# A change to a kernel

A Trainium2 kernel in raw Bass. Each change is traced through the code before it is run; then its result is given, and at the end why.

## The inputs

From the reference program:

~~~python
D_MODEL = 1024
BATCH = 1
SEQ = 128
DEPTH = 2
DEC_BATCH = 1
DEC_SEQ = 512
PAST_LEN = 128
GRID_W = 64
MIX_W = D_MODEL
N_HEADS = 4
QK_DIM = 64
V_DIM = 2 * QK_DIM
ATTN_W = N_HEADS * V_DIM
F_GROUPS = 4
F_CH = (MIX_W - ATTN_W) // F_GROUPS
FOURIER_W = F_GROUPS * F_CH
QK_W = N_HEADS * 2 * QK_DIM
IN_W = 2 * QK_W + ATTN_W + FOURIER_W
ROPE_THETA = 10000.0
Q_BLOCK = 128
D_FF = 2816
N_EXPERTS = 8
TOP_K = 2
D_FF_E = 1024
N_DENSE = (DEPTH + 1) // 2
N_MOE = DEPTH // 2
N_MOD = 6
EPS = 1e-6
kernel_name = "hybrid_diffattn_fnet_prefix_dit_step"
_drawn_inputs = setup_inputs
def setup_inputs(seed: int = 0) -> dict:
    key = jax.random.key(seed)
    ks = jax.random.split(key, 24)
    D = D_MODEL
    def nrm(k, shape, s):
        return jax.random.normal(k, shape, jnp.float32) * s
    return {
        "x_prompt": nrm(ks[0], (BATCH, SEQ, D), 1.0),
        "x_sample": nrm(ks[1], (DEC_BATCH, DEC_SEQ, D), 1.0),
        "cache_k": nrm(ks[2], (DEC_BATCH, DEPTH, PAST_LEN, N_HEADS, 2, QK_DIM), 1.0),
        "cache_v": nrm(ks[3], (DEC_BATCH, DEPTH, PAST_LEN, N_HEADS, V_DIM), 1.0),
        "c": nrm(ks[4], (DEC_BATCH, D), 1.0),
        "c_ctx": nrm(ks[5], (D,), 1.0),
        "g_attn_pre": 1.0 + nrm(ks[6], (DEPTH, D), 0.05),
        "g_attn_post": 1.0 + nrm(ks[7], (DEPTH, D), 0.05),
        "g_ffn_pre": 1.0 + nrm(ks[8], (DEPTH, D), 0.05),
        "g_ffn_post": 1.0 + nrm(ks[9], (DEPTH, D), 0.05),
        "w_ada": nrm(ks[10], (DEPTH, D, N_MOD * D), 0.5 * D ** -0.5),
        "b_ada": nrm(ks[11], (DEPTH, N_MOD * D), 0.01),
        "w_in": nrm(ks[12], (DEPTH, D, IN_W), D ** -0.5),
        "lam_params": nrm(ks[13], (DEPTH, 4, QK_DIM), 0.1),
        "g_subln": 1.0 + nrm(ks[14], (DEPTH, V_DIM), 0.05),
        "w_fnet": nrm(ks[15], (DEPTH, F_GROUPS, F_CH, F_CH), F_CH ** -0.5),
        "w_out": nrm(ks[16], (DEPTH, MIX_W, D), MIX_W ** -0.5),
        "w_gate": nrm(ks[17], (N_DENSE, D, D_FF), D ** -0.5),
        "w_up": nrm(ks[18], (N_DENSE, D, D_FF), D ** -0.5),
        "w_down": nrm(ks[19], (N_DENSE, D_FF, D), D_FF ** -0.5),
        "w_router": nrm(ks[20], (N_MOE, D, N_EXPERTS), D ** -0.5),
        "e_gate": nrm(ks[21], (N_MOE, N_EXPERTS, D, D_FF_E), D ** -0.5),
        "e_up": nrm(ks[22], (N_MOE, N_EXPERTS, D, D_FF_E), D ** -0.5),
        "e_down": nrm(ks[23], (N_MOE, N_EXPERTS, D_FF_E, D), D_FF_E ** -0.5),
    }
def setup_inputs(seed=0):
    import zlib
    import numpy as np
    out = dict(_drawn_inputs(seed))
    spreads = {}
    factors = {}
    for name, (base, spread) in spreads.items():
        noise = np.random.default_rng([zlib.crc32(name.encode()), seed]).standard_normal(out[name].shape)
        drawn = base * np.exp(spread * noise) if base else spread * noise
        out[name] = __import__('jax').numpy.asarray(drawn.astype(out[name].dtype))
    for name, factor in factors.items():
        out[name] = (out[name] * factor).astype(out[name].dtype)
    return out
~~~

## The kernel

This version passes the check below. Parts that the changes do not touch are left out, as marked.

~~~python
import itertools
import math
from contextlib import ExitStack
import numpy as np
import concourse.bass as bass
from concourse import mybir
from concourse.alu_op_type import AluOpType as ALU
F32 = mybir.dt.float32
F32R = mybir.dt.float32r
U32 = mybir.dt.uint32
I32 = mybir.dt.int32
ACT = mybir.ActivationFunctionType
AX = mybir.AxisListType
D = 1024
KC = D // 128
L = 2
T_LAT, T_CTX, PAST = 512, 128, 128
T = T_LAT + T_CTX
NT = T // 128
H, QK, V = 4, 64, 128
# ... lines 21 to 37 left out
SCALE = QK ** -0.5
HALF = T // 2
BANK = 512
# ... lines 41 to 76 left out
        self.total = [0] * 8
# ... lines 78 to 89 left out
        before, k = self.total[b], self.per.get(b, 0) if self.i is not None else 0
# ... lines 91 to 93 left out
def build(nc, dram, out):
# ... lines 95 to 101 left out
    with ExitStack() as ctx:
        def sem(name):
            return ctx.enter_context(nc.semaphore(name))
# ... lines 105 to 107 left out
        def sb(name, shape, dt=F32):
            off = top[0]
            top[0] += (int(np.prod(shape[1:])) * 4 + 31) // 32 * 32
            return at(name, shape, dt, off)
# ... lines 112 to 121 left out
        o_all = at("o_all", [128, NT, H * V], F32, act_off + half_kc)
        probs = at("probs", [128, 2, 2, T], F32, act_off + 3 * half_kc)
        o_norm = at("o_norm", [128, NT, H * V], F32, act_off + 2 * half_kc)
# ... lines 125 to 132 left out
        qT = at("qT", [128, H, T], F32, m_off + 10240)
        kT = at("kT", [128, H, T + PAST], F32, m_off + 20480)
        vt = at("vt", [128, NT + 1, H * V], F32, m_off + 32768)
        rope_t = at("rope_t", [128, T_LAT], F32, m_off + 45056)
        aT = at("aT", [128, 2, T], F32, m_off + 45056)
        q_low = at("q_low", [128, H, T], F32R, m_off + 10240)
        k_low = at("k_low", [128, H, T + PAST], F32R, m_off + 20480)
# ... lines 140 to 165 left out
        c_high = at("c_high", [128, H, PAST], F32R, gate_off + 6144)
        NCONST = 4 * 128 + 2 * T_LAT + 8 + SLOTS + 128 + NT + 2 + 2
        const_off = top[0]
        consts = sb("consts", [128, NCONST])
        ident, rot, c128, s128 = (consts[:, 128 * i:128 * (i + 1)] for i in range(4))
        cos_r, sin_r = consts[:, 512:512 + T_LAT], consts[:, 512 + T_LAT:512 + 2 * T_LAT]
        iota8 = consts[:, 512 + 2 * T_LAT:512 + 2 * T_LAT + 8]
        iota_s = consts[:, 520 + 2 * T_LAT:520 + 2 * T_LAT + SLOTS]
        tri = consts[:, 520 + 2 * T_LAT + SLOTS:520 + 2 * T_LAT + SLOTS + 128]
# ... lines 175 to 185 left out
        ssq = sb("ssq", [128, L * 40])
        msq = sb("msq", [128, L * 40])
        rstd = sb("rstd", [128, L * 40])
        part = sb("part", [128, L, NT])
        mhalf = sb("mhalf", [128, 20])
        lamt = sb("lamt", [64, L, 4])
        lam2 = sb("lam2", [64, L, 2])
# ... lines 193 to 199 stand in the diff
        sfar = sb("sfar", [128, NT * H])
        o_junk = at("o_junk", [128, V], F32, act_off + 8192)
        gcol = sb("gcol", [128, KC, 2])
        w_rt = sb("w_rt", [128, KC, E])
        rt_h = sb("rt_h", [128, KC, E], F32R)
        rt_l = sb("rt_l", [128, KC, E], F32R)
        cond = at("cond", [128, KC, 32], F32, top[0])
# ... lines 207 to 219 left out
        both = sb("both", [128, NT, E])
# ... lines 221 to 226 left out
        total = sb("total", [128, E])
# ... lines 228 to 240 left out
        hn_d = nc.dram_tensor("hn_d", (T + SLOTS, D), F32, kind="Internal").ap()
        sum_d = nc.dram_tensor("sum_d", (T + SLOTS, D), F32, kind="Internal").ap()
        list_d = nc.dram_tensor("list_d", (128 * COLS_T, 2), F32, kind="Internal").ap()
        assert top[0] <= nc.sbuf_usable_end, top[0]
        ps = ctx.enter_context(nc.psum_tensor("ps", [128, 8 * BANK], F32))
        def bank(b, lo, hi):
# ... lines 247 to 254 stand in the diff
            n = w_slot(unit_no["in", l, 5])
            return tuple(w[n][:, :].rearrange("p (h n) -> p h n", h=H) for w in (wh, wl))
        def gate_up(b, up):
            return ps[:, b * BANK:(b + 2) * BANK].rearrange("p (a n) -> p a n", a=2)[:, :, up * COLS:(up + 1) * COLS]
        raw_landed = [sem(f"raw_landed{s}") for s in range(RING)]
        wh_ready, wl_ready = sem("wh_ready"), sem("wl_ready")
        sums_used = sem("sums_used")
        bank_full = [sem(f"bank_full{b}") for b in range(8)]
        bank_free = [sem(f"bank_free{b}") for b in range(8)]
# ... lines 264 to 276 left out
        nmax_ready, a_ready = sem("nmax_ready"), sem("a_ready")
# ... lines 278 to 309 left out
        def in_time(mx, g):
            return mx[:, 4 + g, 0:T_LAT].rearrange("p (n a) -> p a n", a=2)
        def named(p):
            return p if isinstance(p, int) else "more"
        fills = Fills()
        block = ctx.enter_context(nc.Block())
        @block.tensor
        def _(pe):
            mm = nc.tensor.matmul
            def fill(key, b):
                before = fills.next(key, b)
                if not (isinstance(before, int) and before == 0):
                    pe.wait_ge(bank_free[b], before)
            def all_read():
                for b in range(8):
                    if fills.total[b]:
                        pe.wait_ge(bank_free[b], fills.total[b])
# ... lines 327 to 335 left out
            def ada(n, b=7):
# ... lines 337 to 344 left out
                last.then_inc(bank_full[b], 1)
            def ada_turn(n, b=7):
# ... lines 347 to 353 left out
                last.then_inc(bank_full[b], 1)
            def turn_norm(l, kind, product):
                all_read()
                m = 2 * l + (kind == "pre_f")
                def turn(c):
                    b = 4 + 2 * (c % 2)
                    fill(("turn", m, c), b)
                    for t in range(NT):
                        if c == 0:
                            pe.wait_ge(z_ready, NT * m + t + 1)
                        last = nc.tensor.transpose(bank(b, t * 128, (t + 1) * 128), z[:, t, c * 128:(c + 1) * 128], ident)
                    last.then_inc(bank_full[b], 1)
# ... lines 366 to 372 left out
                pe.wait_ge(bank_free[4], fills.total[4])
                pe.wait_ge(bank_free[6], fills.total[6])
            def first_products(n, keys):
                def product(k):
                    if k == 0:
                        pe.wait_ge(wl_ready, split_no[n] + 1)
                        fill(keys[0], 0)
                        fill(keys[1], 2)
                    for j, b in ((0, 0), (1, 2)):
# ... lines 382 to 384 left out
                        if k == KC - 1:
                            last.then_inc(bank_full[b], 1)
                return product
            def router_products(k):
                if k == 0:
                    fill(("router",), 0)
                for w, xp in ((rt_h, hn_h), (rt_l, hn_h), (rt_h, hn_l)):
                    for j in range(2):
                        last = mm(bank(j, 0, HALF)[0:E], w[:, k, :], xp[:, k, j * HALF:(j + 1) * HALF],
                                  start=(k == 0 and w is rt_h and xp is hn_h), stop=(k == KC - 1 and xp is hn_l))
                if k == KC - 1:
                    last.then_inc(bank_full[0], 1)
            def proj_in(l):
                for u in range(1, 6):
                    n = unit_no["in", l, u]
                    pe.wait_ge(wl_ready, split_no[n] + 1)
                    for j in range(2):
                        c = 2 * u + j
                        b = 2 * (c % 4)
                        fill(("in", l, c), b)
                        three([bank(b, 0, HALF), bank(b + 1, 0, HALF)],
                              lambda w, k, j=j: w[:, k * COLS + j * 128:k * COLS + j * 128 + 128],
                              [(0, HALF), (HALF, T)], w_slot(n), range(KC)).then_inc(bank_full[b], 1)
                all_read()
                for c in range(2 * H):
                    pe.wait_ge(q_out if c % 2 == 0 else k_out, H * l + c // 2 + 1)
                    fill(("rot", l, c), c)
                    mm(bank(c, 0, T_LAT), rot, (qT if c % 2 == 0 else kT)[:, c // 2, 0:T_LAT],
                       start=True, stop=True).then_inc(bank_full[c], 1)
                for u in range(6, 8):
                    n = unit_no["in", l, u]
                    pe.wait_ge(wl_ready, split_no[n] + 1)
                    for t in range(NT):
                        b = (5 * (u - 6) + t) % 8
                        fill(("val", l, u - 6, t), b)
                        for k in range(KC):
                            for i, (xp, w) in enumerate(((hn_h, wh), (hn_h, wl), (hn_l, wh))):
                                last = mm(bank(b, 0, COLS), xp[:, k, t * 128:(t + 1) * 128],
                                          w[w_slot(n)][:, k * COLS:(k + 1) * COLS],
                                          start=(k == 0 and i == 0), stop=(k == KC - 1 and i == 2))
                        last.then_inc(bank_full[b], 1)
                all_read()
            def attention(l):
                pe.wait_ge(v_out, 2 * NT * (l + 1))
                pe.wait_ge(cache_landed, 32 * (l + 1))
                steps = [(h, t) for h in range(H) for t in range(NT)]
                def scores(s):
                    h, t = steps[s]
                    pe.wait_ge(rope_ready, 2 * H * l + 2 * h + 2)
# ... lines 434 to 442 stand in the diff
                        keys = ((c_high, k_low, c_high), (kh, k_low, kh))[1 - cached]
                        n_k = PAST if cached else T_LAT
# ... lines 445 to 482 stand in the diff
                    pe.wait_ge(params_landed, 96)
                for i, m in enumerate((c128, s128)):
                    b = (0, 7)[i]
                    fill(("m12", l, i), b)
                    mm(bank(b, 0, 512), m, w_fn[:, :], start=True, stop=True).then_inc(bank_full[b], 1)
            def fourier(l):
                pe.wait_ge(m12_ready, 2 * (l + 1))
                pe.wait_ge(fold_ready, 2 * (l + 1))
                for g2 in range(2):
                    for t in range(NT):
                        b = 2 + (NT * g2 + t) % 6
                        fill(("z", l, t, g2), b)
                        for g in (2 * g2, 2 * g2 + 1):
                            src = fT[:, g, T_LAT:T] if t == 4 else fold[:, g, t // 2, t % 2 * 128:(t % 2 + 1) * 128]
                            last = mm(bank(b, 256 * (g % 2), 256 * (g % 2) + 256), src,
                                      m12[:, g, :, :].rearrange("p a e -> p (a e)"), start=True, stop=True)
                        last.then_inc(bank_full[b], 1)
                n = unit_no["dft", l, 0]
                pe.wait_ge(wl_ready, split_no[n] + 1)
                for g in range(G):
                    pe.wait_ge(zl_ready, 2 * NT * l + NT * (g // 2) + 4)
                    fill(("mf", l, g), g)
                    for odd in range(2):
                        for t in range(2):
                            for i in range(2):
                                for j, (zz, w) in enumerate(((z_h, wh), (z_h, wl), (z_l, wh))):
                                    col = ((2 * t + i) * 2 + odd) * 256
                                    last = mm(bank(g, odd * 256, (odd + 1) * 256), zz[:, 2 * odd + t, g, i * 128:(i + 1) * 128],
                                              w[w_slot(n)][:, col:col + 256],
                                              start=(t == 0 and i == 0 and j == 0), stop=(t == 1 and i == 1 and j == 2))
                    last.then_inc(bank_full[g], 1)
# ... lines 514 to 516 left out
                fill(("mfc", l), 4)
                for g in range(G):
                    for i in range(2):
                        for j, (zz, w) in enumerate(((z_h, dft_h), (z_h, dft_l), (z_l, dft_h))):
                            last = mm(bank(4, g * 128, (g + 1) * 128), zz[:, 4, g, i * 128:(i + 1) * 128],
                                      w[:, i * 128:(i + 1) * 128], start=(i == 0 and j == 0), stop=(i == 1 and j == 2))
                last.then_inc(bank_full[4], 1)
                pe.wait_ge(o_ready, H * NT * (l + 1))
                for h in range(H):
                    b = (6, 0, 2, 4)[h]
                    pe.wait_ge(bank_free[b + 1], fills.total[b + 1])
                    fill(("sub", l, h), b)
                    for t in range(NT):
                        last = nc.tensor.transpose(bank(b, t * 128, (t + 1) * 128), o_norm[:, t, h * V:(h + 1) * V], ident)
                    last.then_inc(bank_full[b], 1)
            def gate_rows(g):
                pe.wait_ge(gcol_ready, g + 1)
                for cond in range(2):
                    for hf in range(2):
                        b = 4 + 2 * cond + hf
                        fill(("gate_bc", g, cond, hf), b)
                        for c in range(4):
                            last = mm(bank(b, c * 128, (c + 1) * 128), gcol[:, 4 * hf + c, cond:cond + 1].broadcast_to([128, 128]),
                                      ident, start=True, stop=True)
                        last.then_inc(bank_full[b], 1)
            def proj_out(l):
                pe.wait_ge(mf_ready, 2 * G * (l + 1))
                for hf in range(2):
                    for kh in range(2):
# ... lines 546 to 549 left out
                        for t in range(NT):
# ... lines 551 to 559 left out
                            if kh == 1:
                                last.then_inc(bank_full[b], 1)
                            elif t == NT - 1:
                                last.then_inc(sums_used, 1)
            def hidden(l, blk):
                for name in ("gate", "up"):
# ... lines 566 to 569 left out
                    for j in range(2):
                        b = 2 * j
                        fill((name, blk, j), b)
                        three([bank(b, 0, HALF), bank(b + 1, 0, HALF)],
                              lambda w, kk, j=j: w[:, kk * COLS + j * 128:kk * COLS + j * 128 + 128],
                              [(0, HALF), (HALF, T)], w_slot(n), range(KC)).then_inc(bank_full[b], 1)
            def down(l, blk):
# ... lines 577 to 579 left out
                for t in range(NT):
                    for hf in range(2):
# ... lines 582 to 589 left out
                        last.then_inc(bank_full[b], 1)
# ... lines 591 to 598 left out
            def turn_rows(key, to, j, b):
# ... lines 600 to 604 left out
                last.then_inc(bank_full[b], 1)
            def first_list():
# ... lines 607 to 611 left out
                last.then_inc(bank_full[3], 1)
            def experts():
                def turn_back(t):
# ... lines 615 to 619 left out
                    last.then_inc(bank_full[b], 1)
# ... lines 621 to 624 left out
                last.then_inc(bank_full[0], 1)
# ... lines 626 to 634 left out
                mm(bank(0, NT * E, (NT + 1) * E), ones[:, :], tsel[:, :], start=True, stop=True).then_inc(bank_full[0], 1)
# ... lines 636 to 640 left out
                def turn_hidden(p, h, q, tiles):
# ... lines 642 to 648 left out
                    last.then_inc(bank_full[b], 1)
                def turn(p, h, tiles, more=True):
                    for j, (kind, q) in enumerate(EXP_UNITS):
                        w_h, w_l = wh[(S_STATIC + j) % RING], wl[(S_STATIC + j) % RING]
                        pe.wait_ge(wl_ready, S_STATIC + j + 1 + h * N_EU + p * (2 * N_EU))
                        if kind != "down":
# ... lines 655 to 658 left out
                            for st in range(tiles):
# ... lines 660 to 667 left out
                                if half:
                                    last.then_inc(bank_full[b + st], 1)
                            if not half:
                                last.then_inc(lower_used, 1)
                            elif tiles == 1:
                                pe.nop().then_inc(bank_full[b + 1], 1)
                        else:
                            pe.wait_ge(ehid_ready, q + 1 + h * EXP_BLK + p * (2 * EXP_BLK))
                            for st in range(tiles):
                                for hf in range(2):
# ... lines 678 to 686 left out
                                    if q == EXP_BLK - 1:
                                        last.then_inc(bank_full[b], 1)
                            if q < EXP_BLK - 1:
                                last.then_inc(sums_used, 1)
                            elif tiles == 1:
                                for hf in range(2):
                                    fill((named(p), h, "y", 1, hf), 6 + hf)
                                    pe.nop().then_inc(bank_full[6 + hf], 1)
# ... lines 695 to 732 left out
            mm(bank(0, 0, 2 * L), ones[0:64, :], lam2[:, :, :].rearrange("p l a -> p (l a)"),
               start=True, stop=True).then_inc(bank_full[0], 1)
# ... lines 735 to 741 left out
            for l in range(L):
# ... lines 743 to 748 left out
                first = first_products(unit_no["gate", 0, 0], [("gate", 0, j) for j in range(2)])
# ... lines 750 to 753 left out
        def full(eng, key, i=0, back=0):
            b, first, k = fills.named[key]
            first -= back * k
            eng.wait_ge(bank_full[b], first + i * k if k else first)
# ... lines 758 to 773 left out
        def free(ins, key):
            ins.then_inc(bank_free[fills.named[key][0]], 1)
        @block.sync
        def _(sp):
# ... lines 778 to 805 left out
            for l in range(L):
                first = unit_no["in", l, 0]
# ... lines 808 to 814 left out
                sp.dma_start(kT[:, :, T_LAT:T], dram["cache_k"][l]).then_inc(cache_landed, 16)
                sp.dma_start(vt[:, NT, :], dram["cache_v"][l]).then_inc(cache_landed, 16)
# ... lines 817 to 825 left out
                sp.dma_start(out["new_k"][l], kT[:, :, T:T + T_CTX]).then_inc(stored, 16)
                sp.dma_start(out["new_v"][l], vt[:, 4, :]).then_inc(stored, 16)
# ... lines 828 to 851 left out
        def _(pool):
# ... lines 853 to 856 left out
            steps = [0]
# ... lines 858 to 863 left out
            def sub_norm(l):
                for s in range(H * NT):
# ... lines 866 to 870 left out
                    pool.wait_ge(pool_step, steps[0] + 1)
                    nc.gpsimd.tensor_scalar(msq[:, c:c + 1], ssq[:, c:c + 1], 1.0 / V, sfar[:, k:k + 1], ALU.mult, ALU.add).then_inc(pool_step, 1)
                    pool.wait_ge(pool_step, steps[0] + 2)
                    nc.gpsimd.tensor_tensor(rstd[:, c:c + 1], msq[:, c:c + 1], mhalf[:, 0:1], ALU.pow).then_inc(pool_step, 1)
                    steps[0] += 3
                    pool.wait_ge(pool_step, steps[0])
                    nc.gpsimd.tensor_scalar(o_norm[:, t, h * V:(h + 1) * V], o_all[:, t, h * V:(h + 1) * V], rstd[:, c:c + 1], None,
                                            ALU.mult).then_inc(o_ready, 1)
            def rsqrt(l, kind, width, no, count=1, eps=EPS):
# ... lines 880 to 883 left out
                pool.wait_ge(pool_step, steps[0])
                nc.gpsimd.tensor_tensor(rstd[:, c:c + count], msq[:, c:c + count], mhalf[:, 0:count], ALU.pow).then_inc(rstd_ready, 1)
            def half_sums(l):
# ... lines 887 to 889 left out
                pool.wait_ge(pool_step, steps[0])
            def rsqrt_mixed(l, t):
# ... lines 892 to 895 left out
                pool.wait_ge(pool_step, steps[0])
# ... lines 897 to 1004 left out
        def _(act):
            def split(k):
# ... lines 1007 to 1010 left out
                nc.scalar.copy(wh[s][:, :], raw[n % RING][:, :]).then_inc(wh_ready, 1)
            def square(l, kind, src, t, to):
                c = stat_col(l, kind, t)
                nc.scalar.activation(to[:, t, :], src[:, t, :], ACT.Square, accum_out=ssq[:, c:c + 1]).then_inc(ssq_ready, 1)
            def normalise(l, kind, t):
                act.wait_ge(rstd_ready, stat_no(l, kind, t))
                c = stat_col(l, kind, t)
                nc.scalar.activation(z[:, t, :], x[:, t, :], ACT.Copy, scale=rstd[:, c:c + 1]).then_inc(z_ready, 1)
            def mixed_square(l, hf, t):
# ... lines 1020 to 1022 left out
                nc.scalar.activation(junk2[:, t, hf * 512:(hf + 1) * 512], bank(b, 0, 512), ACT.Square,
                                     accum_out=ssq[:, c:c + 1] if hf else part[:, l, t:t + 1]).then_inc(ssq_ready if hf else half_ready, 1)
# ... lines 1025 to 1042 left out
            def norm_high(l, kind):
# ... lines 1044 to 1046 left out
                for c in range(KC):
                    b = fills.named["turn", m, c][0]
# ... lines 1049 to 1051 left out
                    nc.scalar.activation(nrm_v[:, c % 2, 0:T_LAT], bank(b, 0, T_LAT), ACT.Identity,
                                         bias=modc[:, l, sh * KC + c, 0:1], scale=mulc[:, m, c, 0:1]).then_inc(nrm_v_ready, 1)
                    act.wait_ge(nrm_v_ready, KC * m + c + 1)
                    act.wait_ge(nrm_c_ready, KC * m + c + 1)
                    nc.scalar.copy(hn_h[:, c, :], nrm_v[:, c % 2, :]).then_inc(nrm_h_ready, 1)
# ... lines 1057 to 1070 left out
            nc.scalar.copy(dft_h[:, :], consts[:, 256:512]).then_inc(act_const, 1)
            nc.scalar.copy(rt_h[:, :, :], w_rt[:, :, :]).then_inc(act_const, 1)
            full(act, ("lam",))
            free(nc.scalar.activation(lame[:, :, :].rearrange("p l a -> p (l a)"), bank(0, 0, 2 * L), ACT.Exp), ("lam",))
# ... lines 1075 to 1081 left out
            for l in range(L):
# ... lines 1083 to 1085 left out
                for u in range(6):
                    ahead(unit_no["in", l, u])
                    for j in range(2):
                        c = 2 * u + j
                        if c < 4:
                            full(act, ("in", l, c))
                            nc.scalar.activation(qT[:, c, :].rearrange("p (a n) -> p a n", a=2), pair(2 * (c % 4)), ACT.Copy,
                                                 scale=-SCALE).then_inc(q_out, 1)
                            act.wait_ge(q_out, H * l + c + 1)
                            act.nop().then_inc(bank_free[2 * (c % 4)], 1)
                        if c >= 8:
                            full(act, ("in", l, c))
                            nc.scalar.copy(fT[:, c - 8, :].rearrange("p (a n) -> p a n", a=2), pair(2 * (c % 4))).then_inc(f_out, 1)
# ... lines 1099 to 1102 left out
                nc.scalar.copy(c_high[:, :, :], kT[:, :, T_LAT:T]).then_inc(qk_cast, 1)
                for c in range(2 * H):
                    act.wait_ge(rope_ready, 2 * H * l + c + 1)
                    src = (qT if c % 2 == 0 else kT)[:, c // 2, 0:T_LAT]
                    nc.scalar.copy((qh if c % 2 == 0 else kh)[:, c // 2, :], src).then_inc(qk_cast, 1)
                def turned(s):
                    full(act, ("aT", l, s))
# ... lines 1110 to 1116 stand in the diff
                    b, count, _ = fills.named["o", l, s]
                    act.wait_ge(bank_free[b], count)
                    if H * NT * l + s:
# ... lines 1120 to 1141 stand in the diff
                act.wait_ge(stored, 32 * (l + 1))
                for g2 in range(2):
                    for t in range(NT):
                        full(act, ("z", l, t, g2))
                        nc.scalar.copy(z_h[:, t, 2 * g2:2 * g2 + 2, :], bank(2 + (NT * g2 + t) % 6, 0, 512).rearrange("p (g e) -> p g e", g=2)).then_inc(zh_ready, 1)
                ahead(unit_no["dft", l, 0])
                act.wait_ge(o_ready, H * NT * (l + 1))
                for g in range(G):
                    full(act, ("mf", l, g))
                    nc.scalar.copy(in_time(mx_h, g), bank(g, 0, T_LAT).rearrange("p (a n) -> p a n", a=2)).then_inc(mf_h_ready, 1)
                full(act, ("mfc", l))
                nc.scalar.copy(mx_h[:, 4:8, T_LAT:T], bank(4, 0, 512).rearrange("p (g n) -> p g n", g=4)).then_inc(mf_h_ready, 1)
                for h in range(H):
                    act.wait_ge(sub_v_ready, H * l + h + 1)
                    nc.scalar.copy(mx_h[:, h, :], sub_v[:, h % 2, :]).then_inc(sub_h_ready, 1)
# ... lines 1157 to 1175 left out
                def high(blk):
                    for j in range(2):
                        act.wait_ge(hv_ready, 2 * blk + j + 1)
                        nc.scalar.copy(hid_h[:, j, :], sg[:, j, :]).then_inc(hid_h_ready, 1)
# ... lines 1180 to 1195 left out
            def exp_split(j, p, h):
                m = N_STATIC + j
                act.wait_ge(raw_landed[m % RING], 16 * (m // RING + 1) + (h + p * 2) * (16 * N_EU // RING))
                nc.scalar.copy(wh[(S_STATIC + j) % RING][:, :], raw[m % RING][:, :]).then_inc(wh_ready, 1)
            for j in range(RING):
                exp_split(j, 0, 0)
            nc.scalar.copy(ident_r[:, :], ident).then_inc(ident_r_ready, 1)
            for t in range(NT):
                full(act, ("ht", t))
                b = fills.named["ht", t][0]
                nc.scalar.copy(hrow[:, t, :], ps[:, b * BANK:b * BANK + D]).then_inc(ht_ready, 1)
# ... lines 1207 to 1209 left out
                if t == 2:
                    act.wait_ge(gexp_ready, 1)
                    nc.scalar.activation(gexp[:, :], gdif[:, :], ACT.Exp).then_inc(gexp_ready, 1)
            def rows_high(key, to, j, p=0):
                turned_by(act, (key, "xg", j), p)
                b = fills.named[key, "xg", j][0]
                nc.scalar.copy(xg[to][:, 2 * j:2 * j + 2, 0, :], bank(b, 0, 2 * SLOTS).rearrange("p (c n) -> p c n", c=2)).then_inc(xh_ready, 1)
# ... lines 1217 to 1221 left out
            def turn(p, h, more=True, nxt=True):
                for q in range(EXP_BLK):
# ... lines 1224 to 1238 left out
                    nc.scalar.copy(ehid_h[:, :, :].rearrange("p a n -> p (a n)"), bank(2 * (q % 2), 0, 2 * SLOTS)).then_inc(ehid_h_ready, 1)
# ... lines 1240 to 1250 left out
                nc.scalar.copy(gslot[:, :], tab[:, two(p * 4 + 2 * h), 1]).then_inc(gslot_taken, 1)
# ... lines 1252 to 1257 left out
                for st in range(2):
                    for hf in range(2):
                        turned_by(act, (named(p), h, "y", st, hf), p)
                        nc.scalar.activation(yrow[:, st, hf * 512:(hf + 1) * 512], bank(4 + 2 * st + hf, 0, 512), ACT.Copy,
                                             scale=gslot[:, st:st + 1]).then_inc(yrow_ready, 1)
# ... lines 1263 to 1277 left out
            for t in range(NT):
                act.wait_ge(sum_here[t], 16)
                c = stat_col(1, "post_f", t)
                nc.scalar.activation(junk2[:, t, :], eacc[:, t, :], ACT.Square, accum_out=ssq[:, c:c + 1]).then_inc(ssq_ready, 1)
        @block.vector
        def _(dve):
            v = nc.vector
            chain = [0]
            def link(ins):
                chain[0] += 1
                ins.then_inc(dve_step, 1)
                dve.wait_ge(dve_step, chain[0])
            def ada_row(l, u):
                full(dve, ("ada_row", l, u))
                b = fills.named["ada_row", l, u][0]
                free(v.tensor_copy(arow[:, :], ps[:, b * BANK:b * BANK + COLS]), ("ada_row", l, u))
            def ada_col(l, u):
                full(dve, ("ada_col", l, u))
                b = fills.named["ada_col", l, u][0]
                free(v.tensor_tensor(modc[:, l, 2 * u:2 * u + 2, :], bank(b, BANK - 4, BANK).rearrange("p (j a) -> p j a", j=2),
                                     vcol[:, l, V_BADA + 2 * u:V_BADA + 2 * u + 2].unsqueeze(2).broadcast_to([128, 2, 2]),
                                     ALU.add), ("ada_col", l, u))
            def ada_done(l, u):
                b, count, _ = fills.named["ada_col", l, u]
# ... lines 1302 to 1326 left out
            def norm_low(l, kind):
# ... lines 1328 to 1330 left out
                def context(c):
# ... lines 1332 to 1334 left out
                    b = fills.named["turn", m, c][0]
                    v.tensor_scalar(nrm_v[:, c % 2, T_LAT:T], bank(b + 1, 0, T_CTX), mulc[:, m, c, 1:2],
# ... lines 1337 to 1345 left out
            def tail(l, kind, produce):
                for t in range(NT + 1):
                    if t < NT:
                        produce(t)
                    if t:
                        residual(l, kind, t - 1)
            def attention(l):
# ... lines 1353 to 1365 stand in the diff
                    w = T if t < 4 else T_CTX
                    for m in range(2):
                        b, count, _ = fills.named["score", l, s, m]
                        dve.wait_ge(bank_free[b], count)
                    link(v.reciprocal(rsum[:, :], ssum[:, 1, t, h:h + 1]))
# ... lines 1371 to 1390 stand in the diff
                    b = (0, 7)[i]
                    v.tensor_scalar(m12[:, :, i, :], bank(b, 0, 512).rearrange("p (g e) -> p g e", g=G),
                                    1.0 if i == 0 else -1.0, None, ALU.mult).then_inc(m12_ready, 1)
                    dve.wait_ge(m12_ready, 2 * l + i + 1)
                    dve.nop().then_inc(bank_free[b], 1)
            def fourier(l):
                for g2 in range(2):
# ... lines 1398 to 1406 left out
                for g in range(G):
                    dve.wait_ge(mf_h_ready, 5 * l + g + 1)
                    v.tensor_tensor(in_time(mx_l, g), bank(g, 0, T_LAT).rearrange("p (a n) -> p a n", a=2), in_time(mx_h, g).bitcast(F32), ALU.subtract).then_inc(mf_ready, 1)
# ... lines 1410 to 1412 left out
                v.tensor_tensor(mx_l[:, 4:8, T_LAT:T], bank(4, 0, 512).rearrange("p (g n) -> p g n", g=4),
                                mx_h[:, 4:8, T_LAT:T].bitcast(F32), ALU.subtract).then_inc(mf_ready, 4)
# ... lines 1415 to 1420 left out
                for h in range(H):
                    full(dve, ("sub", l, h))
                    b = fills.named["sub", l, h][0]
                    if h >= 2:
                        dve.wait_ge(mxa_ready, H * l + h - 1)
                    v.tensor_scalar(sub_v[:, h % 2, :], ps[:, b * BANK:b * BANK + T], gsub[:, l:l + 1], None, ALU.mult).then_inc(sub_v_ready, 1)
# ... lines 1427 to 1499 left out
            def route():
# ... lines 1501 to 1529 left out
                for t in range(NT):
                    ins = v.tensor_scalar(pick[:, t, :], iota_s, slot_c[:, t:t + 1], None, ALU.is_equal)
                ins.then_inc(pick_ready, 1)
# ... lines 1533 to 1665 left out
            for l in range(L):
# ... lines 1667 to 1671 left out
                for c in range(4, 8):
                    b = 2 * (c % 4)
                    full(dve, ("in", l, c))
                    v.tensor_copy(kT[:, c - 4, 0:HALF], bank(b, 0, HALF)).then_inc(dve_step, 1)
                    v.tensor_copy(kT[:, c - 4, HALF:T_LAT], bank(b + 1, 0, T_LAT - HALF)).then_inc(dve_step, 1)
                    chain[0] += 2
                    dve.wait_ge(dve_step, chain[0])
                    v.tensor_copy(kT[:, c - 4, T:T + T_CTX], bank(b + 1, T_LAT - HALF, HALF)).then_inc(k_out, 1)
# ... lines 1680 to 1694 left out
                v.tensor_tensor(k_low[:, :, T_LAT:T], kT[:, :, T_LAT:T], c_high[:, :, :].bitcast(F32), ALU.subtract).then_inc(qk_low, 1)
# ... lines 1696 to 1709 left out
                for u in range(2):
                    for t in range(NT):
                        full(dve, ("val", l, u, t))
                        v.tensor_copy(vt[:, t, u * 256:(u + 1) * 256], bank((5 * u + t) % 8, 0, 256)).then_inc(v_out, 1)
# ... lines 1714 to 1744 left out
                def summed(t):
                    rs = (2 * t, 2 * t + 1)
                    add_down(N_BLK - 1, rs)
                    for r in rs:
                        dve.wait_ge(bank_free[4 + r % 4], fills.named["down", N_BLK - 1, r][1])
# ... lines 1750 to 1781 left out
    both = np.stack(dft(T_LAT))[:, :T_LAT // 2].reshape(2, 2, 128, T_LAT // 2, 2)
# ... lines 1783 to 1797 left out
        return np.concatenate(parts, axis=2).transpose(1, 0, 2).reshape(128, UNIT)
# ... lines 1799 to 1855 left out
~~~

## The check

Each version is built for the chip and then run in the instruction-level simulator with its race detector on. The run must end, and the outputs must be finite and agree with the reference within bounds. A version can fail by a data race, a semaphore race, a deadlock, NaN or inf, wrong values, a read of memory that it has not written, or a refusal by the build. The simulator fills memory that was never written with NaN and refuses most reads of bytes that still belong to an earlier tile. The race detector takes semaphore waits and drains, with what follows from them, as order. Queue order serves between TensorE's matmuls and transposes, except in the row-tile case below; on another engine it does not order a compute instruction's write after an earlier compute instruction's read, whatever the distance. It also counts as data races, when nothing orders them, two engines on one PSUM bank and 32-partition quadrant, reads included; two matmuls from different row tiles of one tiling mode into one bank and quadrant; and two Pool instructions in which different Q7 cores both read or both write the same 16 partitions, the cores being counted from each operand's start partition. A wait on an engine's compute instruction covers its earlier compute instructions. Most reads of SBUF or PSUM bytes last written under another tensor's name are refused, padding included.

## Change 1, to the kernel above

~~~diff
--- before.py
+++ after.py
@@ -193,7 +193,7 @@
         lame = sb("lame", [128, L, 2])
         nlam = sb("nlam", [128, L])
         gsub = sb("gsub", [128, L])
-        smn = sb("smn", [128, 2])
+        smn = sb("smn", [128, 2, 2])
         ssum = sb("ssum", [128, 2, NT, H])
         rsum = sb("rsum", [128, 1])
         coef = sb("coef", [128, 1])
@@ -247,8 +247,11 @@
             return ps[:, b * BANK + lo:b * BANK + hi]
         def pair(b):
             return ps[:, b * BANK:(b + 2) * BANK].rearrange("p (a n) -> p a n", a=2)[:, :, 0:HALF]
-        def wide_bank(b):
-            return ps[:, b * BANK:b * BANK + T]
+        def score_bank(s, m):
+            return ((0, 3), (2, 5))[s % 2][m]
+        def score_at(s, m):
+            lo = score_bank(s, m) * BANK - s % 2 * PAST
+            return ps[:, lo:lo + T_LAT + PAST]
         def w_slot(n):
             return split_no[n] % RING
         def qk_high(l):
@@ -434,9 +437,10 @@
                     pe.wait_ge(qk_low, (2 * H + 1) * l + 2 * h + 3)
                     if t == 4:
                         for m in range(2):
-                            fill(("score", l, s, m), 2 * m)
-                            mm(bank(2 * m, 0, T_CTX), qT[64 * m:64 * m + 64, h, T_LAT:T], kT[64 * m:64 * m + 64, h, T:T + T_CTX],
-                               start=True, stop=True).then_inc(bank_full[2 * m], 1)
+                            b = score_bank(s, m)
+                            fill(("score", l, s, m), b)
+                            mm(bank(b, 0, T_CTX), qT[64 * m:64 * m + 64, h, T_LAT:T], kT[64 * m:64 * m + 64, h, T:T + T_CTX],
+                               start=True, stop=True).then_inc(bank_full[b], 1)
                         return
                     qh, kh = qk_high(l)
                     for cached in range(2):
@@ -445,38 +449,39 @@
                         for i, (q, k) in enumerate(zip((qh, qh, q_low), keys)):
                             lo = T_LAT if cached and k is k_low else 0
                             for m in range(2):
+                                b = score_bank(s, m)
                                 if not cached and i == 0:
-                                    fill(("score", l, s, m), 2 * m)
-                                last = mm(bank(2 * m + cached, 0, n_k), q[64 * m:64 * m + 64, h, t * 128:(t + 1) * 128],
+                                    fill(("score", l, s, m), b)
+                                first = b * BANK + (0, T_LAT, 0, -PAST)[2 * (s % 2) + cached]
+                                last = mm(ps[:, first:first + n_k], q[64 * m:64 * m + 64, h, t * 128:(t + 1) * 128],
                                           k[64 * m:64 * m + 64, h, lo:lo + n_k], start=(i == 0), stop=(i == 2))
                                 if cached and i == 2:
-                                    last.then_inc(bank_full[2 * m], 1)
+                                    last.then_inc(bank_full[b], 1)
                 def turn_probs(s):
                     no = 20 * l + s
                     tiles = 5 if s % NT < 4 else 1
                     pe.wait_ge(a_ready, no + 1)
-                    fill(("aT", l, s), 4)
+                    fill(("aT", l, s), 6)
                     for i in range(tiles):
-                        last = nc.tensor.transpose(bank(4, i * 128, (i + 1) * 128), probs[:, s % 2, 0, i * 128:(i + 1) * 128], ident)
-                    last.then_inc(bank_full[4], 1)
+                        last = nc.tensor.transpose(bank(6, i * 128, (i + 1) * 128), probs[:, s % 2, 0, i * 128:(i + 1) * 128], ident)
+                    last.then_inc(bank_full[6], 1)
                 def values(s):
                     h, t = steps[s]
-                    tiles = [0, 1, 2, 3, 5] if t < 4 else [4]
-                    pe.wait_ge(bank_free[4], fills.named["aT", l, s][1])
-                    fill(("o", l, s), 6)
+                    tiles = [4] if t == 4 else [5, 0, 1, 2, 3] if s % 2 else [0, 1, 2, 3, 5]
+                    pe.wait_ge(bank_free[6], fills.named["aT", l, s][1])
+                    fill(("o", l, s), 7)
                     for i, kt in enumerate(tiles):
-                        last = mm(bank(6, 0, V), aT[:, s % 2, i * 128:(i + 1) * 128], vt[:, kt, h * V:(h + 1) * V],
+                        last = mm(bank(7, 128, 128 + V), aT[:, s % 2, i * 128:(i + 1) * 128], vt[:, kt, h * V:(h + 1) * V],
                                   start=(i == 0), stop=(i == len(tiles) - 1))
-                    last.then_inc(bank_full[6], 1)
-                for s in range(len(steps)):
-                    scores(s)
-                    if s >= 2:
-                        values(s - 2)
-                    if s:
-                        turn_probs(s - 1)
-                values(len(steps) - 2)
-                turn_probs(len(steps) - 1)
-                values(len(steps) - 1)
+                    last.then_inc(bank_full[7], 1)
+                pe.wait_ge(bank_free[7], fills.total[7])
+                for s in range(len(steps) + 3):
+                    if s < len(steps):
+                        scores(s)
+                    if 2 <= s < len(steps) + 2:
+                        turn_probs(s - 2)
+                    if s >= 3:
+                        values(s - 3)
                 all_read()
             def channel_transform(l):
                 if l == 1:
@@ -1110,7 +1115,7 @@
                     if s >= 2:
                         full(act, ("o", l, s - 2))
                     w = T if s % NT < 4 else 128
-                    free(nc.scalar.copy(aT[:, s % 2, 0:w], bank(4, 0, w)), ("aT", l, s))
+                    free(nc.scalar.copy(aT[:, s % 2, 0:w], bank(6, 0, w)), ("aT", l, s))
                 def o_square(s):
                     h, t = divmod(s, NT)
                     c = stat_col(l, "sub") + t * H + h
@@ -1120,22 +1125,21 @@
                         act.wait_ge(osq_ready, H * NT * l + s)
                     nc.scalar.activation(o_junk[:, :], o_all[:, t, h * V:(h + 1) * V], ACT.Square,
                                          accum_out=ssq[:, c:c + 1]).then_inc(osq_ready, 1)
-                for s in range(H * NT):
+                for s in range(H * NT + 2):
                     h, t = divmod(s, NT)
-                    for m in range(2):
-                        act.wait_ge(nmax_ready, 40 * l + 2 * s + m + 1)
-                        src = wide_bank(2 * m) if t < 4 else bank(2 * m, 0, T_CTX)
-                        dst = probs[:, s % 2, m, 0:T] if t < 4 else probs[:, s % 2, m, 0:T_CTX]
-                        if s >= 2 and m == 0:
-                            full(act, ("aT", l, s - 2))
-                        free(nc.scalar.activation(dst, src, ACT.Exp, bias=smn[:, m:m + 1], scale=-1.0,
-                                                  accum_out=ssum[:, m, t, h:h + 1]), ("score", l, s, m))
-                    if s >= 3:
-                        o_square(s - 3)
-                    if s:
-                        turned(s - 1)
-                o_square(H * NT - 3)
-                turned(H * NT - 1)
+                    if s < H * NT:
+                        for m in range(2):
+                            act.wait_ge(nmax_ready, 40 * l + 2 * s + m + 1)
+                            src = score_at(s, m) if t < 4 else bank(score_bank(s, m), 0, T_CTX)
+                            dst = probs[:, s % 2, m, 0:T] if t < 4 else probs[:, s % 2, m, 0:T_CTX]
+                            if s >= 2 and m == 0:
+                                full(act, ("aT", l, s - 2))
+                            free(nc.scalar.activation(dst, src, ACT.Exp, bias=smn[:, s % 2, m:m + 1], scale=-1.0,
+                                                      accum_out=ssum[:, m, t, h:h + 1]), ("score", l, s, m))
+                    if s >= 2:
+                        turned(s - 2)
+                    if s >= 4:
+                        o_square(s - 4)
                 o_square(H * NT - 2)
                 o_square(H * NT - 1)
                 ahead(unit_no["dft", l, 0], 1)
@@ -1353,13 +1357,13 @@
                 def drain_o(s):
                     h, t = divmod(s, NT)
                     full(dve, ("o", l, s))
-                    free(v.tensor_copy(o_all[:, t, h * V:(h + 1) * V], bank(6, 0, V)), ("o", l, s))
+                    free(v.tensor_copy(o_all[:, t, h * V:(h + 1) * V], bank(7, 128, 128 + V)), ("o", l, s))
                 def lowest(s, m):
                     full(dve, ("score", l, s, m))
                     if s % NT < 4:
-                        ins = v.tensor_reduce(smn[:, m:m + 1], wide_bank(2 * m), AX.X, ALU.min)
+                        ins = v.tensor_reduce(smn[:, s % 2, m:m + 1], score_at(s, m), AX.X, ALU.min)
                     else:
-                        ins = v.tensor_reduce(smn[:, m:m + 1], bank(2 * m, 0, T_CTX), AX.X, ALU.min)
+                        ins = v.tensor_reduce(smn[:, s % 2, m:m + 1], bank(score_bank(s, m), 0, T_CTX), AX.X, ALU.min)
                     ins.then_inc(nmax_ready, 1)
                 def difference(s):
                     h, t = divmod(s, NT)
@@ -1371,20 +1375,20 @@
                     link(v.tensor_scalar(coef[:, :], ssum[:, 0, t, h:h + 1], rsum[:, 0:1], nlam[:, l:l + 1], ALU.mult, ALU.mult))
                     p0, p1 = probs[:, s % 2, 0, 0:w], probs[:, s % 2, 1, 0:w]
                     v.scalar_tensor_tensor(out=p0, in0=p1, scalar=coef[:, 0:1], in1=p0, op0=ALU.mult, op1=ALU.add).then_inc(a_ready, 1)
-                for s in range(H * NT):
-                    lowest(s, 0)
-                    lowest(s, 1)
+                for s in range(H * NT + 1):
+                    if s >= 4:
+                        drain_o(s - 4)
+                    if s < H * NT:
+                        lowest(s, 0)
+                        lowest(s, 1)
                     if s == NT - 1:
                         halves = fT[:, :, 0:T_LAT].rearrange("p g (a n) -> p g a n", a=2)
                         v.tensor_tensor(fold[:, :, 0, :], halves[:, :, 0, :], halves[:, :, 1, :], ALU.add).then_inc(fold_ready, 1)
                         v.tensor_tensor(fold[:, :, 1, :], halves[:, :, 0, :], halves[:, :, 1, :], ALU.subtract).then_inc(fold_ready, 1)
                     if s:
                         difference(s - 1)
-                    if s >= 2:
-                        drain_o(s - 2)
-                difference(H * NT - 1)
-                drain_o(H * NT - 2)
-                drain_o(H * NT - 1)
+                for s in range(H * NT - 3, H * NT):
+                    drain_o(s)
             def channel_transform(l):
                 for i in range(2):
                     full(dve, ("m12", l, i))
~~~

### Trace

1. Diff in order.
- `smn` grows from [128, 2] to [128, 2, 2].
- `wide_bank` goes. `score_bank(s, m)` gives banks 0/3 for even s and 2/5 for odd s. `score_at` gives 640 columns, starting 128 columns early for odd s.
- PE `scores`: the t == 4 case uses the new bank, and latent and cached products get new column starts.
- PE `turn_probs`: bank 4 becomes 6, so five tiles cover bank 6 and columns 0..127 of bank 7.
- PE `values`: bank 6 becomes bank 7 columns 128..255, and tile 5 comes first for odd s.
- PE loop: `turn_probs` lags by 2 and `values` by 3. A wait on `bank_free[7]` is added before the loop.
- ACT `turned`: reads bank 6. The loop runs 22 trips, with `turned(s - 2)` and `o_square(s - 4)`.
- DVE: `drain_o` reads bank 7, `lowest` uses `smn[:, s % 2, ...]` and `score_at`, and `drain_o(s - 4)` comes first in each of 21 trips, with three drains at the end.

2. `smn` space. It was 8 bytes per partition and is now 16. `sb` rounds each to 32, so `top` does not move. The operand `smn[:, s % 2, m:m + 1]` is [128, 1], a legal bias. `lowest(s, m)` writes it and the exp waits on `nmax_ready` at `40 * l + 2 * s + m + 1` before reading it. Reuse: `lowest(2, m)` overwrites slot 0 in DVE trip 2. `difference(0)` in trip 1 waited for `bank_free` of both scores of step 0, hence for both exps. That closes the WAR.

3. Score columns, by number.
- s = 0, m = 0: latent at 0..511 (bank 0), cached at 512..639 (bank 1, columns 0..127).
- s = 0, m = 1: latent in bank 3, cached in bank 4 columns 0..127.
- s = 1, m = 0: b = 2, latent at 1024..1535, cached at 1024 - 128 = 896..1023, which is bank 1 columns 384..511.
- s = 1, m = 1: latent in bank 5, cached in bank 4 columns 384..511.
Each matmul stays inside one bank of 512 fp32. `score_at(1, 0)` starts at 896 and is 640 long, which matches. Bytes of the two parities are disjoint, but banks 1 and 4 serve both.

4. Is each group's accumulation intact? In bank 1 the cached group of s = 0 has its three matmuls before PE begins s = 1. The later `start=True` clears bits and leaves the finished data. Values survive this.

5. Value order. For odd s the probabilities lie as cached, then latent. Tiles `[5, 0, 1, 2, 3]` pair tile 0 with `vt[:, 5]`, the cache rows, and the rest with the latent rows. Even s keeps `[0, 1, 2, 3, 5]`. For t == 4, one tile with `vt[:, 4]`; the parity of s only chooses the bank. Sums and minima do not depend on order, so the arithmetic agrees.

6. Does anything keep PE's s = 1 cached product away from readers of s = 0 in bank 1? PE trip 0 issues `scores(0)` only; trip 1 begins with `scores(1)`. Its waits are `rope_ready`, `qk_low` and `fill(("score", l, 1, m), b)`, with b = 2 or 5. `fill` is `pe.wait_ge(bank_free[b], before)`, on `bank_free[2]` and `bank_free[5]`. The readers of s = 0 release through `free(...)` on `bank_free[0]` and `bank_free[3]`. For s = 1 no earlier score filled bank 2 or 5, so those waits cover only uses before attention. The three cached matmuls into 896..1023 therefore have no order after
 `v.tensor_reduce(smn[:, s % 2, m:m + 1], score_at(s, m), ...)` for s = 0, which reads 0..639, bank 1 included, nor after the ACT exp that reads the same 640 columns. Both readers waited only on `bank_full[0]` or `nmax_ready`. PE writing and DVE or ACT reading one bank and quadrant is the collision that the Trainium skill's PSUM page describes: different columns of one bank do not help, and the guard has to be by bank and quadrant. All 128 partitions are involved.

7. The same in the middle. At s = 2, `fill` waits for `bank_free[0]`, released by the exp of s = 0. Its cached product goes to bank 1 columns 0..127, while `lowest(1, 0)` and the exp of s = 1 read 896..1023. Those release `bank_free[2]`. PE's trip 1 has neither `turn_probs` nor `values`, so no `a_ready` wait stands between. Again unordered.

8. Reader against reader. DVE trip 1 runs `lowest(1, 0)`, which reads bank 1 and 2, before `difference(0)`. Nothing before it on DVE waits for the exp of (0, 0), which reads banks 0 and 1 on ACT. The `bank_full[2]` wait gives order after PE's work, which does not wait for that exp. Two engines read bank 1 unordered, and reads count.

9. Bank 7. `turn_probs(s)` with five tiles writes bank 7 columns 0..127, and `turned(s)` reads 640 columns from bank 6. `values` writes columns 128..255. In PE trip 3, `turn_probs(1)` is followed by `values(0)`, whose wait is `bank_free[6]` for aT of step 0 only. ACT's `turned(1)` may then be reading bank 7. The fill for bank 7 counts o drains, not aT copies. This is a second collision. Trip 4's `turn_probs(2)` needs `a_ready` of step 2, given by DVE trip 3; `drain_o(0)` stands in DVE trip 4, so its read of bank 7 also meets the transpose unordered. The added wait on `fills.total[7]` precedes the loop once and does not reach these.

10. Could the loops deadlock instead? The exp of s waits for `aT(s - 2)`, issued in PE trip s after `scores(s)`. `scores(s)` needs the exp of s - 2, which is earlier on ACT. `turned(s - 2)` waits for o of s - 4, issued in PE trip s - 1. `drain_o(s - 4)` on DVE trip s needs that same o, whose aT came in ACT trip s - 2. No cycle appears. `turn_probs` for s = 19 falls in trip 21 and `values(19)` in trip 22, inside `len(steps) + 3` = 23 trips.

11. Tail counts. `o_square` covers 0..17 in trips 4..21 and then 18 and 19. `drain_o` covers 0..16 in trips 4..20 and then 17..19. Each o is freed once. Probabilities are overwritten only after the `full` on aT of s - 2, and `aT` slot s % 2 only after the `full` on o of s - 2. SBUF reuse is ordered.

12. Weighing. Arithmetic, space and counts hold. The first fault met is at layer 0, step 1: the cached scores written to bank 1 while DVE and ACT reads of step 0 in bank 1 are not ordered with them. The missing order does not depend on schedule. The reads by two engines in bank 1 and the sharing of bank 7 follow. The forecast is a data race reported as a PSUM bank conflict.

Verdict before the run: it fails with a data race (chance of passing: 4 in 100).

### Result

The version failed with a data race.

~~~text
PsumBankConflict: PSUM bank conflict (core 0): DVE READ(ps) and the earlier PE WRITE(ps) both use PSUM bank 1, partitions 0-31, and nothing orders them: the earlier instruction is PE instruction #970 and engine DVE is only synchronized with PE instructions through #958.
Prior Instruction I-1273 :  PE Matmult out=[dt.float32@ps_set+896:[[4096, 128], [1, 128]]] in=[dt.float32r@c_high_105_set:[[512, 64], [1, 128]], dt.float32r@q_low_77_set+128:[[2560, 64], [1, 128]]] start_tensor_calc=False stop_tensor_calc=True tile_size=(64, 128) tile_position=(0, 0)  update:S[bank_full2]++1
Current Instruction I-18050 : DVE TensorReduce wait:S[bank_full0]>=9 out=[dt.float32@smn_125_set:[[4, 128], [1, 1]]] in=[dt.float32@ps_set:[[4096, 128], [1, 640]]] op=AluOpType.min axis=AxisListType.X  update:S[nmax_ready]++1
~~~

## Trying a fix

Step 6 found it: PE #970, the +896 product of step 1, is the unordered write, and the DVE minimum over 0..639 the read, synchronized only through #958. A repair must order each cached product after the previous step's exp and, for step 9, alternate bank 7's users.

~~~diff
--- before.py
+++ after.py
@@ -451,4 +451,6 @@
                             for m in range(2):
                                 b = score_bank(s, m)
+                                if cached and i == 0 and s:
+                                    pe.wait_ge(bank_free[score_bank(s - 1, m)], fills.named["score", l, s - 1, m][1])
                                 if not cached and i == 0:
                                     fill(("score", l, s, m), b)
@@ -462,4 +464,5 @@
                     tiles = 5 if s % NT < 4 else 1
                     pe.wait_ge(a_ready, no + 1)
+                    pe.wait_ge(bank_free[7], fills.total[7])
                     fill(("aT", l, s), 6)
                     for i in range(tiles):
@@ -479,8 +482,8 @@
                     if s < len(steps):
                         scores(s)
+                    if s >= 3:
+                        values(s - 3)
                     if 2 <= s < len(steps) + 2:
                         turn_probs(s - 2)
-                    if s >= 3:
-                        values(s - 3)
                 all_read()
             def channel_transform(l):
~~~

Banks 1 and 4 pass to a new step only after the exp that waited for the minimum. Bank 7 goes transpose, copy, values, drain, next transpose. Latent products still run ahead. The main new risk is a deadlock: exp of s now waits through aT of s - 2 for the drain of s - 3, which needs only exp of s - 1, so no cycle. No space or count changes. A hidden fault in left-out lines remains possible. Chance of passing: 86 in 100.

The patched version passed the check.

The pass confirms that scores alternating over banks 0 to 5 work once the shared banks are guarded; the guard for banks 1 and 4 and the order for bank 7 were not tested apart, and the patched version was not run on a chip. The patch cures the fault. It gives up the overlap of a cached product with the previous step's exp, and of a transpose with the previous drain. The new bank 7 wait also holds back t == 4 transposes, which touch only bank 6. In the forecast, "needs only exp of s - 1" is false: `drain_o(s - 3)` also waits for `("o", l, s - 3)` and follows `lowest(s, m)` in DVE's queue.

## Why change 1 failed

The rule is the check's: one bank and quadrant, whatever the columns. The Trainium skill's PSUM page states it for the chip too.

Before the change, each m had one bank pair in every step. `fill` waited for the exp that read both banks, and that exp followed the reduce through `nmax_ready`. A chip would be harmed when the accesses overlap: that page measured the collision error and wrong reads even at disjoint columns. This kernel on a chip: not run.

The trace in hindsight. The forecast was right, and step 6 decided it. One false phrase, in step 1: "comes first in each of 21 trips". `drain_o(s - 4)` is guarded by `if s >= 4`, so it runs in trips 4 to 20, 17 trips, as step 11 counts. Step 8 (two readers in bank 1) and step 9 (bank 7 shared by the probability transposes and the values) hold in the code but were not reported. The patched version orders both. It keeps the score columns, the value order, the doubled `smn` and the longer lag, so its pass supports steps 2 to 5 and 11; for step 10 it shows only that the loops end with the added waits.

To carry over. When PSUM regions are repacked so that alternating steps spill into a neighbouring bank, list every bank each step touches and check that every access, read or write, is ordered against each other engine's accesses to the same bank and 32-partition quadrant, not only against those to the bank that names the semaphore.
